# A change to a kernel

A Trainium2 kernel in raw Bass. Each change is traced through the code before it is run; then its result is given, and at the end why.

## The inputs

From the reference program:

~~~python
D_MODEL = 1024
BATCH = 1
SEQ = 256
DEPTH = 2
GRID_W = 64
CTX_LEN = 256
N_MOD = 9
D_FF = 2816
EPS = 1e-6
ROPE_BASE = 10000.0
RET_WIDTH = D_MODEL // 2
RET_HEADS = 4
RET_HEAD_DIM = RET_WIDTH // RET_HEADS
RET_CHUNK = 128
S5_WIDTH = D_MODEL - RET_WIDTH
S5_GROUP = 16
S5_GROUPS = S5_WIDTH // S5_GROUP
S5_STATE = 64
S5_DT_MIN = 0.001
S5_DT_MAX = 0.1
AB_IN_WIDTH = 4 * RET_WIDTH + S5_WIDTH
NA_HEADS = 16
NA_HEAD_DIM = D_MODEL // NA_HEADS
NA_KH_MAX = 8
NA_KW = 16
NA_QBLOCK_W = 16
NA_KSPAN_W = 2 * NA_KW
NEG_INF = -1e30
kernel_name = "hybrid_retention_s5_natten_macaron_dit"
~~~

The reference program's inputs, by name, type and shape:

~~~text
x: float32 [1, 256, 1024]
c: float32 [1, 1024]
ctx: float32 [1, 256, 1024]
c_ctx: float32 [1024]
w_mod: float32 [2, 1024, 9216]
b_mod: float32 [2, 9216]
norm_g: float32 [2, 3, 1024]
ffn_w1: float32 [2, 2, 1024, 5632]
ffn_w2: float32 [2, 2, 2816, 1024]
w_in_ab: float32 [1, 1024, 2560]
w_out_ab: float32 [1, 1024, 1024]
ret_decay_logit: float32 [1, 2, 4]
s5_lam_re: float32 [1, 2, 32, 64]
s5_lam_im: float32 [1, 2, 32, 64]
s5_log_dt: float32 [1, 2, 32]
s5_b_re: float32 [1, 2, 32, 64, 16]
s5_b_im: float32 [1, 2, 32, 64, 16]
s5_c_re: float32 [1, 2, 32, 16, 64]
s5_c_im: float32 [1, 2, 32, 16, 64]
s5_d: float32 [1, 512]
s5_glu_w: float32 [1, 512, 512]
s5_glu_b: float32 [1, 512]
na_w_qkv: float32 [1, 1024, 3072]
na_w_o: float32 [1, 1024, 1024]
na_rpb: float32 [1, 16, 15, 31]
final_g: float32 [1024]
~~~

## The kernel

This version passes the check below. Parts that the changes do not touch are left out, as marked.

~~~python
from contextlib import ExitStack
import numpy as np
import concourse.bass as bass
from concourse import mybir
F32 = mybir.dt.float32
F32R = mybir.dt.float32r
ALU = mybir.AluOpType
ACT = mybir.ActivationFunctionType
AX = mybir.AxisListType
P = 128
D = 1024
KT = D // P
NCTX = 256
NLAT = 256
T = NCTX + NLAT
# ... lines 16 to 35 left out
BASE, SIZE, ORDER = {}, {}, []
_n = 0
for _name, _count in SEGMENTS:
    BASE[_name], SIZE[_name] = _n, _count
    ORDER.append(_name)
    _n += _count
TILES = _n
MOD_BESIDE = {"ffn0.up0": (8, 2, 1, 5), "ffn0.down0": (18, 1, 0, 4), "ffn0.up1": (22, 2, 0, 5),
              "ffn1.up0": (32, 2, 1, 5), "ffn1.down0": (42, 1, 0, 4), "ffn1.up1": (46, 2, 0, 5),
              "ffn2.up0": (56, 2, 1, 5), "ffn2.down0": (66, 1, 0, 4), "ffn2.up1": (70, 2, 0, 1)}
MOD_LOADS = {}
_at = [0, 0]
for _name in ORDER:
    if _name in MOD_BESIDE:
        MOD_LOADS[_name] = tuple(_at)
# ... lines 51 to 56 stand in the diff
MAGIC = 1.5 * 2 ** 23
LN2_HI, LN2_LO = 0.693359375, -2.12194440e-4
TWO_PI = float(np.nextafter(np.float32(2 * np.pi), np.float32(0)))
# ... lines 60 to 91 left out
def weight_tiles(x):
    tiles = np.zeros((TILES, P, 2048), np.float32)
# ... lines 94 to 102 left out
    w_in = column_tiles(x["w_in_ab"][0], 256)
    put("s5_in", w_in[8:])
    put("ret_in", w_in[:8])
    put("glu", column_tiles(x["s5_glu_w"][0], 256))
    put("ab_out", column_tiles(x["w_out_ab"][0], 256))
    qkv = column_tiles(x["na_w_qkv"][0], 256)
    for n, segment in enumerate(("na_q", "na_k", "na_v")):
        put(segment, qkv[4 * n:4 * n + 4])
    put("na_out", column_tiles(x["na_w_o"][0], 256))
    return tiles
def laid_out(x):
    out = {"tiles": weight_tiles(x)}
    out["h"] = np.concatenate([x["ctx"][0], x["x"][0]]).T.reshape(KT, P, T).transpose(1, 0, 2)
    cond = np.stack([x["c_ctx"], x["c"][0]])
    out["cond"] = np.repeat(cond.reshape(1, 2 * D), P, 0)
    out["columns"] = np.concatenate(
# ... lines 119 to 124 stand in the diff
                      .reshape(KT, P, KT, 2 * P))
    def by_state(a):
        return a.reshape(2, 16, 2, 64).transpose(2, 3, 1, 0).reshape(P, 32)
    dt = np.repeat(x["s5_log_dt"][0][:, :, None], 64, 2)
    out["s5_rows"] = np.stack([by_state(a) for a in (x["s5_lam_re"][0], x["s5_lam_im"][0], dt)], 1).reshape(P, 96)
    skip = np.zeros((32, 16, 32), np.float32)
    skip[np.arange(32), :, np.arange(32)] = x["s5_d"][0].reshape(16, 32).T
    out["s5_skip"] = skip.reshape(32, 512)
    b = np.stack([x["s5_b_re"][0], x["s5_b_im"][0]]).reshape(2, 2, 16, 2, 64, 16)
    out["s5_b"] = b.transpose(3, 4, 0, 2, 1, 5).reshape(P, 1024)
    c = np.stack([x["s5_c_re"][0], x["s5_c_im"][0]]).reshape(2, 2, 16, 2, 16, 64)
    out["s5_c"] = c.transpose(3, 5, 0, 2, 1, 4).reshape(P, 1024)
    out["decay"] = np.repeat(x["ret_decay_logit"][0].reshape(1, 8), P, 0)
    p, hd, r, c = np.ogrid[0:P, 0:NH, 0:6, 0:GRID_W]
    at = hd * RELH * RELW + (5 - p // GRID_W + r) * RELW - 48 + p % GRID_W + c
    rpb = x["na_rpb"].reshape(-1)
# ... lines 141 to 146 stand in the diff
        def sbuf(name, shape, dt=F32, scope=ctx):
            return scope.enter_context(nc.sbuf_tensor(name, shape, dt))
        const = sbuf("const", [P, C_END])
# ... lines 150 to 159 left out
        w_raw = sbuf("w_raw", [P, 2, 2048])
        w_hi = sbuf("w_hi", [P, 2, 2048], F32R)
        w_lo = sbuf("w_lo", [P, 2, 2048], F32R)
# ... lines 163 to 171 left out
        sq = sbuf("sq", [P, 2, T])
        sq_acc = sbuf("sq_acc", [P, T])
        stat = sbuf("stat", [P, 2 * 2 * 2 * (P + 1)])
        scaled = sbuf("scaled", [P, 2, T])
        normed = sbuf("normed", [P, 2, T])
# ... lines 177 to 243 left out
        const_in, ident_in, columns_in, cond_in = sem("const_in"), sem("ident_in"), sem("columns_in"), sem("cond_in")
        set_done = sem("set_done")
        cond_ready = sem("cond_ready")
        w_in = [sem("w_in0"), sem("w_in1")]
        hi_ready, lo_ready = sem("hi_ready"), sem("lo_ready")
        pe_done = sem("pe_done")
        ps_free = [sem("ps_free0"), sem("ps_free1")]
        mod_in = [sem("mod_in0"), sem("mod_in1")]
        h_in = [sem(f"h_in{n}") for n in range(KT // 2)]
        start_in = [sem(f"start_in{n}") for n in range(KT)]
        start_even, start_hi, start_lo = sem("start_even"), sem("start_hi"), sem("start_lo")
        start_product, start_copied, start_turned = sem("start_product"), sem("start_copied"), sem("start_turned")
        start_gain = sem("start_gain")
        mod_summed, mod_ready = sem("mod_summed"), sem("mod_ready")
        sil_ready, g_split = sem("sil_ready"), sem("g_split")
        sq_ready, sq_summed = sem("sq_ready"), sem("sq_summed")
        total_ready, std_ready = sem("total_ready"), sem("std_ready")
        rstd_ready, rstd_spread = sem("rstd_ready"), sem("rstd_spread")
        scaled_ready, a_hi_ready = sem("scaled_ready"), sem("a_hi_ready")
        a_ready, gain_ready = sem("a_ready"), sem("gain_ready")
        half_done, h_half, sq_part, half_summed = sem("half_done"), sem("h_half"), sem("sq_part"), sem("half_summed")
        open_hi, open_lo = sem("open_hi"), sem("open_lo")
        g_hi_ready, normed_lat = sem("g_hi_ready"), sem("normed_lat")
        dve_chain = sem("dve_chain")
        final_ready = sem("final_ready")
        s5_sem = {n: sem("s5_" + n) for n in (
# ... lines 270 to 272 left out
        ret_sem = {n: sem("ret_" + n) for n in (
            "loads", "gam_in", "qk", "swapped", "rope", "gam", "exp1", "slope", "least", "cross", "exp2", "mask", "s", "p", "o",
            "osq", "kept", "gated", "sum", "std", "rstd", "spread", "mixed", "cast", "mix", "y_split", "ymix")}
        na_sem = {n: sem("na_" + n) for n in (
# ... lines 277 to 282 stand in the diff
        FFN_AT = [slice(t0, T) for t0 in FFN_T0[:3]] + [LAST_AT]
        NORM_T0 = (0, 0, 0, 0, 0, NCTX, NCTX)
        AFTER_NORM = ("ffn0.up0", "s5_in", "ffn1.up0", "ffn2.up0", "na_k", "ffn3.up0")
        def width(segment):
            if "down" in segment:
                return BLOCKS[int(segment[-1])] * P
            return 4 * 256 if segment == "glu" else 2048
        def g_base(segment):
            return 22 * int(segment[3]) + (BLOCKS[0] if segment.endswith("1") else 0)
        def segment_of(n):
            for s in ORDER:
                if BASE[s] <= n < BASE[s] + SIZE[s]:
# ... lines 295 to 326 left out
        prob = [scaled[:, 0], scaled[:, 1], normed[:, 0], normed[:, 1]]
        decay_of = [sq[:]] + [decay[:, n] for n in range(3)]
        cross_of = [prod[:, 0:512]] + [cross[:, n] for n in range(3)]
        ahead = [scaled[:, 0], scaled[:, 1], normed[:, 0], normed[:, 1]]
        hsq = [sq[:, 0], sq[:, 1], normed[:, 0], normed[:, 1]]
# ... lines 332 to 334 left out
        def early(value, n):
            return isinstance(value, int) and value < n
        def mod_at(segment, it, slot):
            first, per, begin, count = MOD_BESIDE.get(segment, (0, 0, 0, 0))
            if slot >= per or early(it, begin):
                return None
# ... lines 341 to 346 stand in the diff
            return j // 2, j % 2, 2 * (j % 2)
        def q_(name):
# ... lines 349 to 366 left out
        def mixer_loads(sp, segment):
            if segment == "ffn0.down0":
                sp.dma_start(pt[:, 0:3, :].rearrange("p a c -> p (a c)"), i["s5_rows"]).then_inc(s5_sem["rows"], 16)
                sp.dma_start(lgam, i["decay"]).then_inc(ret_sem["gam_in"], 16)
            if segment == "ret_in":
                sp.wait_ge(pe_done, BASE["s5_in"])
                sp.dma_start(lag[:], i["lags"]).then_inc(ret_sem["loads"], 16)
                sp.wait_ge(s5_sem["b"], 2)
                sp.dma_start(skip[:].rearrange("p q c -> p (q c)"), i["s5_skip"]).then_inc(s5_sem["skip"], 16)
            if segment == "ffn1.up0":
                sp.wait_ge(ret_sem["ymix"], 4)
                sp.dma_start(cond[:].rearrange("p v c -> p (v c)"), i["cond"]).then_inc(cond_in, 16)
            if segment in BIAS_BESIDE:
                sp.wait_ge(pe_done, BASE["na_k"])
                n = 8 * BIAS_BESIDE.index(segment)
                sp.dma_start(bias[:, n:n + 8].rearrange("p h r c -> p (h r c)"), i["na_bias"][:, n * 384:(n + 8) * 384]
                             ).then_inc(na_sem["bias"], 16)
        @block.sync
        def _(sp):
            def fetch_mod(segment, it, slot):
                u = mod_at(segment, it, slot)
                if u is None:
                    return
                per, begin = MOD_BESIDE[segment][1:3]
                sp.wait_ge(mod_ready, u if per == 1 or early(it, begin + 1) else u - 1)
                src = i["w_mod"][bass.ds(u, 1)].rearrange("a p c -> (a p) c")
                sp.dma_start(mod_raw[:, slot].rearrange("p a c -> p (a c)"), src).then_inc(mod_in[slot], 16)
            def fetch_weights(n, size, slot):
                if not early(n, 2):
# ... lines 396 to 404 stand in the diff
                        fetch_weights(n + 1, width(segment), 1 - slot)
# ... lines 406 to 411 stand in the diff
            sp.dma_start(columns[:], i["columns"]).then_inc(columns_in, 16)
            for n in range(KT // 2):
                sp.dma_start(h[:, 2 * n:2 * n + 2, :].rearrange("p k t -> p (k t)"),
                             i["h"][:, 2 * n:2 * n + 2, :].rearrange("p k t -> p (k t)")).then_inc(h_in[n], 16)
            sp.dma_start(const[:, C_IDENT:C_IDENT + P], i["const"][:, C_IDENT:C_IDENT + P]).then_inc(ident_in, 16)
# ... lines 417 to 422 left out
                fetch_start(m)
            sp.dma_start(const[:, P:C_END], i["const"][:, P:C_END]).then_inc(const_in, 16)
# ... lines 425 to 430 stand in the diff
                    sp.wait_ge(mod_ready, FIRST_UNITS)
                if segment == "ffn0.down1":
# ... lines 433 to 440 stand in the diff
            for k in range(KT):
                sp.wait_ge(final_ready, k + 1)
                sp.dma_start(out[k], out_t[:, k, :]).then_inc(out_stored, 16)
# ... lines 444 to 454 stand in the diff
                def finish(it, slot):
                    act.wait_ge(pe_done, BASE[segment] + 2 * it + slot + 1)
                    nc.scalar.activation(sil[:, slot, t0:T], ps[slot][:, 0, t0:T], ACT.Silu).then_inc(sil_ready, 1)
                    act.wait_ge(ps_free[slot], BASE[segment] // 2 + it + 1)
                    g = g_hi[:, bass.ds(2 * it + slot, 1), FFN_AT[int(segment[3])]].rearrange("p a t -> p (a t)")
                    nc.scalar.activation(g, gated[:, slot, t0:T], ACT.Copy).then_inc(g_hi_ready, 1)
                def body(it, last):
                    for slot in range(2):
# ... lines 463 to 468 stand in the diff
                    finish(0, 1)
# ... lines 470 to 476 stand in the diff
                t0 = NORM_T0[k_norm]
                per = 1 if "down" in last_h_tile(k_norm) else 2
# ... lines 479 to 484 left out
                nc.scalar.activation(sq[:, slot, t0:T], h[:, bass.ds(k, 1), t0:T].rearrange("p a t -> p (a t)"),
                                     ACT.Square).then_inc(sq_ready, 1)
            def down(segment):
                nxt = segment_of(BASE[segment] + SIZE[segment])
                k_norm = NORM_BESIDE.get(segment)
                tiles = SIZE[segment]
                def step(t, slot, first=False):
                    if segment == "ab_out" and t == 0:
                        pass
                    elif not (isinstance(t, int) and t == tiles - 1):
                        split_hi(BASE[segment] + t + 1, width(segment), 1 - slot)
                    elif nxt:
                        split_hi(BASE[segment] + t + 1, width(nxt), 0)
                    if k_norm and not first:
                        if "down" in segment:
                            square(k_norm, t - 1, 1 - slot)
                        else:
# ... lines 502 to 517 stand in the diff
                        prepare(0)
                else:
                    for t in range(tiles):
                        step(t, t % 2, t == 0)
            def halved_norm(k_norm):
                n = BASE[AFTER_NORM[k_norm]]
                last = range(norm_first(k_norm), KT)
                def square_half(k, half):
# ... lines 526 to 531 left out
                    ins = nc.scalar.activation(sq[:, k % 2, b:e], h[:, k, b:e], ACT.Square)
# ... lines 533 to 542 left out
                nc.scalar.activation(warm[:], eps[:], ACT.Sqrt)
                for k in last:
                    square_half(k, 0)
                root(0)
                for k in range(3):
                    high(k, 0)
                act.wait_ge(w_in[1], 8 * (n + 2))
                act.wait_ge(pe_done, n)
                nc.scalar.activation(w_hi[:, 1, 0:1024], w_raw[:, 1, 0:1024], ACT.Copy).then_inc(open_hi, 1)
                for k in last:
                    square_half(k, 1)
                high(3, 0)
                nc.scalar.activation(w_hi[:, 1, 1024:2048], w_raw[:, 1, 1024:2048], ACT.Copy).then_inc(hi_ready, 1)
# ... lines 556 to 577 left out
            def begin():
                def start_rows(m):
# ... lines 580 to 582 left out
                    nc.scalar.activation(start_row[:, m % 2, :], bank[m % 2][:, 0:2 * P], ACT.Copy).then_inc(start_copied, 1)
# ... lines 584 to 588 left out
                for n in range(KT // 2):
# ... lines 590 to 592 left out
                    nc.scalar.activation(scaled[:, n % 2, :], h[:, 2 * n, :], ACT.Square).then_inc(start_even, 1)
# ... lines 594 to 596 left out
                act.wait_ge(w_in[0], 16)
                nc.scalar.activation(w_hi[:, 0, 0:512], w_raw[:, 0, 0:512], ACT.Copy).then_inc(start_hi, 1)
                nc.scalar.activation(w_hi[:, 0, 512:2048], w_raw[:, 0, 512:2048], ACT.Copy).then_inc(hi_ready, 1)
# ... lines 600 to 627 left out
                    nc.scalar.activation(lg[2], lg[1], ACT.Ln, bias=ones[:, 0:1]).then_inc(ret_sem["exp1"], 1)
            def mixer0():
                S, R = s5_sem, ret_sem
# ... lines 631 to 638 stand in the diff
                            ins = nc.scalar.activation(
                                us[32 * s:32 * s + 32, 8 * j + q:8 * j + q + 5:4, :],
                                ps[j][32 * q:32 * q + 32, :, s::4], ACT.Copy)
                    ins.then_inc(S["us_act"], 1)
                def evacuate(j):
                    n = base + j
                    act.wait_ge(pe_done, n + 1)
                    p = ps[j % 2]
                    if j < 4:
                        nc.scalar.activation(qk[:, 2 * j:2 * j + 2, :], p[:, :, :], ACT.Copy).then_inc(R["qk"], 1)
                    elif j < 6:
                        nc.scalar.activation(vtok[:, :, (j - 4) * 256:(j - 3) * 256],
                                             p.rearrange("p a (b c) -> p (a b) c", b=2), ACT.Copy).then_inc(ps_free[j % 2], 1)
# ... lines 652 to 688 left out
                def turned(pair):
                    act.wait_ge(S["turned"], pair + 1)
                    nc.scalar.activation(vt[:, pair % 2].rearrange("p a b -> p (a b)"), bank[1 + pair % 2][:],
                                         ACT.Copy).then_inc(S["vt"], 1)
                def kernel_rows(pair):
# ... lines 694 to 697 left out
                    for s in range(4):
                        at = 224 * ql + 32 * (3 - s)
                        ins = nc.scalar.activation(kt[32 * s:32 * s + 32, b % 2, ql, :], ps_sum[0:32, at:at + P], ACT.Copy)
# ... lines 701 to 706 left out
                                                   bank[0][32 * t:32 * t + 32, q * P:(q + 1) * P], ACT.Gelu_apprx_tanh)
                    ins.then_inc(S["gelu"], 1)
                angles(0)
# ... lines 710 to 716 stand in the diff
                turned(1)
                def slopes(hd):
                    act.wait_ge(R["loads"], 16)
                    act.wait_ge(R["gam"], 2)
                    act.wait_ge(S["v" if hd == 0 else "y"], 16)
                    nc.scalar.activation(decay_of[hd][:, 0, :], lag[:], ACT.Copy, scale=lg[4][:, 4 + hd:5 + hd]).then_inc(R["slope"], 1)
# ... lines 723 to 728 left out
                def keep(hd):
                    act.wait_ge(R["o"], hd + 1)
                    nc.scalar.activation(hsq[hd], ps_sum[:], ACT.Square).then_inc(R["osq"], 1)
                    nc.scalar.activation(heads[:, hd, :], ps_sum[:], ACT.Copy).then_inc(R["kept"], 1)
                def sigmoids(j):
                    act.wait_ge(pe_done, BASE["glu"] + j + 1)
# ... lines 735 to 738 left out
                for b in range(8):
                    if b:
# ... lines 741 to 747 stand in the diff
                        turned(2 * b + 2)
                        turned(2 * b + 3)
# ... lines 750 to 780 left out
                for hd in range(4):
                    act.wait_ge(R["mixed"], hd + 1)
                    nc.scalar.activation(a_hi[:, 4 + hd, :], heads[:, hd, :], ACT.Copy).then_inc(R["cast"], 1)
                down("ab_out")
            def mixer1():
                N = na_sem
                norm(4)
                for segment in ("na_k", "na_q", "na_v"):
                    for j in range(4):
# ... lines 790 to 792 left out
                        act.wait_ge(pe_done, n + 1)
# ... lines 794 to 815 left out
                def copy_turned(j):
# ... lines 817 to 820 left out
                    nc.scalar.activation(prob_t[:, at:at + 2, :], ps[1][:, :, :], ACT.Copy).then_inc(N["copied"], 1)
                def high(tile):
                    act.wait_ge(N["o"], 4 * tile + 4)
                    nc.scalar.activation(
                        a_hi[:, tile, LAST_AT].rearrange("p (r c) -> p r c", c=GRID_W),
                        bank[tile % 2][:, 0:NLAT].rearrange("p (r c) -> p r c", c=GRID_W)[:, :, ::-1],
                        ACT.Copy).then_inc(N["hi"], 1)
# ... lines 828 to 849 left out
        def _(dve):
            chain = [0]
            def link(ins):
# ... lines 853 to 862 stand in the diff
                    c, v = n // 2, n % 2
                    if between and n == 2:
# ... lines 865 to 870 left out
                at = bass.ds(2 * u, 2)
# ... lines 872 to 882 left out
            def up(segment):
                t0 = FFN_T0[int(segment[3])]
                opens = segment in AFTER_NORM
# ... lines 886 to 889 left out
                def low(j, slot):
                    dve.wait_ge(g_hi_ready, g_base(segment) + j + 1)
                    hi, lo = [x[:, bass.ds(j, 1), FFN_AT[int(segment[3])]].rearrange("p a t -> p (a t)") for x in (g_hi, g_lo)]
                    nc.vector.tensor_tensor(lo, gated[:, slot, t0:T], hi.bitcast(F32), ALU.subtract).then_inc(g_split, 1)
                def body(it, last):
                    for slot in range(2):
                        nxt = width(segment) if not (last and slot) else width(segment_of(BASE[segment] + SIZE[segment]))
                        def between():
                            if not early(2 * it + slot, 1):
                                low(2 * it + slot - 1, 1 - slot)
# ... lines 900 to 905 stand in the diff
                    low(0, 0)
                    gating(0, 1)
                else:
# ... lines 909 to 915 stand in the diff
            def residual(n, slot, at, pair, t0, gated_by=gate):
                dve.wait_ge(pe_done, n + 1)
                for m in range(pair):
                    for half, b, e in halves(t0):
                        ins = nc.vector.scalar_tensor_tensor(
                            h[:, bass.ds(at + m, 1), b:e].rearrange("p a t -> p (a t)"),
                            ps[slot][:, m, b:e], gated_by[:, half, bass.ds(at + m, 1)],
                            h[:, bass.ds(at + m, 1), b:e].rearrange("p a t -> p (a t)"), ALU.mult, ALU.add)
                ins.then_inc(ps_free[slot], 1)
            def down(segment):
# ... lines 926 to 932 left out
                nxt = segment_of(BASE[segment] + SIZE[segment])
                def body(it, last):
                    for slot in range(2):
                        n = BASE[segment] + 2 * it + slot
                        def between():
                            if not (last and slot):
                                split_lo(n + 1, width(segment), 1 - slot)
                            elif nxt:
                                split_lo(n + 1, width(nxt), 1 - slot)
                        mod_beside(segment, it, slot, between)
                        if segment == "ffn0.down1" and 2 * it + slot < KT - 1:
                            prepare(2 * it + slot + 1)
                        if segment == "ffn0.down0" and last and slot:
# ... lines 946 to 951 stand in the diff
                else:
                    with dve.Fori(0, SIZE[segment] // 2 - 1) as it:
                        body(it, False)
                body(SIZE[segment] // 2 - 1, True)
            def halved_norm(k_norm):
# ... lines 957 to 965 left out
                def root_mean_half(half):
# ... lines 967 to 970 left out
                    parts = bank[half][:, 0:12].rearrange("p (n t) -> p t n", t=4)
# ... lines 972 to 975 left out
                def scale(k, half):
                    b, e = HALVES[half][1:]
                    if k >= 4:
                        dve.wait_ge(a_ready, made(k_norm, k - 4, half))
                    nc.vector.scalar_tensor_tensor(ahead[k % 4][:, b:e], h[:, k, b:e], gain[:, half, k:k + 1],
                                                   bank[half][:, b:e], ALU.mult, ALU.mult).then_inc(scaled_ready, 1)
                def low(k, half):
                    b, e = HALVES[half][1:]
                    dve.wait_ge(a_hi_ready, made(k_norm, k, half))
                    nc.vector.scalar_tensor_tensor(a_lo[:, k, b:e], ahead[k % 4][:, b:e],
                                                   modv[:, col(k_norm, 0) + k, half:half + 1],
                                                   a_hi[:, k, b:e].bitcast(F32), ALU.add, ALU.subtract).then_inc(a_ready, 1)
# ... lines 988 to 1002 left out
                dve.wait_ge(pe_done, n)
# ... lines 1004 to 1007 left out
                nc.vector.tensor_tensor(w_lo[:, 1, 0:1024], w_raw[:, 1, 0:1024], w_hi[:, 1, 0:1024].bitcast(F32),
                                        ALU.subtract).then_inc(open_lo, 1)
                low(3, 0)
                root_mean_half(1)
                dve.wait_ge(hi_ready, n + 2)
                nc.vector.tensor_tensor(w_lo[:, 1, 1024:2048], w_raw[:, 1, 1024:2048], w_hi[:, 1, 1024:2048].bitcast(F32),
                                        ALU.subtract).then_inc(lo_ready, 1)
# ... lines 1015 to 1021 left out
            def norm(k_norm):
# ... lines 1023 to 1034 left out
                def scale(k):
                    if k >= 4:
                        dve.wait_ge(a_ready, KT * PART_BASE[k_norm] + k - 3)
# ... lines 1038 to 1044 left out
                for k in range(KT):
                    dve.wait_ge(a_hi_ready, KT * PART_BASE[k_norm] + k + 1)
                    nc.vector.scalar_tensor_tensor(a_lo[:, k, LAST_AT], ahead[k % 4][:, NCTX:T],
                                                   modv[:, col(k_norm, 0) + k, 1:2],
                                                   a_hi[:, k, LAST_AT].bitcast(F32), ALU.add, ALU.subtract).then_inc(a_ready, 1)
# ... lines 1050 to 1053 left out
            def begin():
                def scale(k):
                    nc.vector.tensor_tensor(scaled[:, k % 2, :], h[:, k, :], ps_sum[:], ALU.mult).then_inc(scaled_ready, 1)
                for n in range(KT // 2):
# ... lines 1058 to 1062 left out
                    nc.vector.tensor_tensor(sq[:, n % 2, :], scaled[:, n % 2, :], normed[:, n % 2, :], ALU.add).then_inc(sq_ready, 2)
                root_mean(0)
                dve.wait_ge(start_hi, 1)
                nc.vector.tensor_tensor(w_lo[:, 0, 0:512], w_raw[:, 0, 0:512], w_hi[:, 0, 0:512].bitcast(F32),
                                        ALU.subtract).then_inc(start_lo, 1)
# ... lines 1068 to 1071 left out
                for k in range(KT):
# ... lines 1073 to 1084 left out
                    nc.vector.tensor_tensor(a_lo[:, k, :], normed[:, k % 2, :], a_hi[:, k, :].bitcast(F32),
                                            ALU.subtract).then_inc(a_ready, 1)
                    if k < KT - 2:
                        scale(k + 2)
                    if k == 0:
                        dve.wait_ge(hi_ready, 1)
                        nc.vector.tensor_tensor(w_lo[:, 0, 512:2048], w_raw[:, 0, 512:2048], w_hi[:, 0, 512:2048].bitcast(F32),
                                                ALU.subtract).then_inc(lo_ready, 1)
                    if k == 1:
                        split_lo(1, 2048, 1)
            def root_mean(k_norm):
                t0 = NORM_T0[k_norm]
                dve.wait_ge(sq_summed, KT * (k_norm + 1))
                parts = ps_sum[:, 0:4 * (3 if k_norm else KT // 2)].rearrange("p (n t) -> p t n", t=4)
                nc.vector.tensor_reduce(total[:, t0 // P:], parts[:, t0 // P:], AX.X, ALU.add).then_inc(total_ready, 1)
# ... lines 1100 to 1214 left out
            def mixer0():
                S, R = s5_sem, ret_sem
                mul, add, sub = ALU.mult, ALU.add, ALU.subtract
                base = BASE["ret_in"]
                norm(1)
                for j in range(2):
                    dve.wait_ge(pe_done, BASE["s5_in"] + j + 1)
# ... lines 1222 to 1229 stand in the diff
                    ins.then_inc(ps_free[j], 1)
                def build_w(b):
# ... lines 1232 to 1299 left out
                        nc.vector.tensor_tensor(x, x, p, add).then_inc(R["rope"] if m == 0 else ps_free[j % 2], 1)
                dve.wait_ge(S["pads"], 1)
# ... lines 1302 to 1315 stand in the diff
                        fraction(b + 1)
                        build_c(b + 1)
# ... lines 1318 to 1345 left out
                def y_mix(j):
                    dve.wait_ge(ps_free[j], (BASE["glu"] + j) // 2 + 1)
# ... lines 1348 to 1354 left out
                dve.wait_ge(pe_done, BASE["glu"])
# ... lines 1356 to 1378 left out
                dve.wait_ge(pe_done, BASE["glu"] + 2)
# ... lines 1380 to 1404 left out
            def mixer1():
# ... lines 1406 to 1426 left out
                def scale_probs(j):
# ... lines 1428 to 1431 left out
                    for n in range(2):
                        nc.vector.tensor_scalar(prob[at + n], prob[at + n], recip[:, 2 * j + n:2 * j + n + 1], None,
                                                ALU.mult).then_inc(N["scaled"], 1)
                def low(tile):
                    dve.wait_ge(N["hi"], tile + 1)
                    nc.vector.tensor_tensor(
# ... lines 1438 to 1440 left out
                        ALU.subtract).then_inc(N["mix"], 1)
# ... lines 1442 to 1474 left out
        def _(pool):
            def add_squares(k_norm):
                t0 = NORM_T0[k_norm]
                pool.wait_ge(sq_summed, KT * k_norm)
                for k in range(1, KT - 2):
# ... lines 1480 to 1482 left out
                    nc.gpsimd.tensor_tensor(sq_acc[:, t0:T], sq[:, 0, t0:T] if k == 1 else sq_acc[:, t0:T],
                                            sq[:, k % 2, t0:T], ALU.add).then_inc(sq_summed, 2 if k == 1 else 1)
            def mixer0():
# ... lines 1486 to 1490 left out
                pool.wait_ge(pe_done, BASE["s5_in"])
# ... lines 1492 to 1507 left out
        def _(pe):
# ... lines 1509 to 1516 left out
            def up(segment):
                t0 = FFN_T0[int(segment[3])]
                def body(it):
                    for slot in range(2):
                        pe.wait_ge(lo_ready, BASE[segment] + 2 * it + slot + 1)
                        pe.wait_ge(ps_free[slot], BASE[segment] // 2 + it)
                        w = [x[:, slot].rearrange("p (k h f) -> p k h f", k=KT, h=2) for x in (w_hi, w_lo)]
                        for k in range(KT):
                            for m in range(2):
                                mm = three(ps[slot][:, m, t0:T], [x[:, k, m] for x in w],
                                           (a_hi[:, k, FFN_AT[int(segment[3])]], a_lo[:, k, FFN_AT[int(segment[3])]]),
                                           k == 0, k == KT - 1)
                        mm.then_inc(pe_done, 1)
                opens = segment in AFTER_NORM
# ... lines 1531 to 1536 left out
            def down(segment):
# ... lines 1538 to 1540 left out
                def tile(it, slot):
                    pe.wait_ge(lo_ready, BASE[segment] + 2 * it + slot + 1)
# ... lines 1543 to 1550 left out
                    mm.then_inc(pe_done, 1)
                its = SIZE[segment] // 2
# ... lines 1553 to 1560 left out
            def close(k_norm, K, pair, weights, rows):
# ... lines 1562 to 1569 left out
                pe.wait_ge(lo_ready, n + 1)
# ... lines 1571 to 1586 left out
                if first == KT - 1:
                    half_sums(sq[:, 0], 1, 1).then_inc(sq_summed, 1)
                part(range(5, 6), 1)
                spread_half(k_norm, 0)
                part(range(6, K), 1).then_inc(pe_done, 1)
# ... lines 1592 to 1602 left out
            def halved_opening(k_norm):
                n = BASE[AFTER_NORM[k_norm]]
                def unit(slot, k, b, e, half):
# ... lines 1606 to 1608 left out
                    for m in range(2):
                        lo = (lambda: pe.wait_ge(a_ready, made(k_norm, k, half))) if slot == 0 and m == 0 else None
                        mm = three(ps[slot][:, m, b:e], [x[:, k, m] for x in w], (a_hi[:, k, b:e], a_lo[:, k, b:e]),
                                   k == 0 and half == 0, k == KT - 1, lo)
                    if k == KT - 1:
                        mm.then_inc(pe_done, 1)
                pe.wait_ge(lo_ready, n + 1)
# ... lines 1616 to 1619 left out
                for k in range(norm_first(k_norm), KT):
                    half_sums(sq[:, k % 2], k - KT + 3, 1).then_inc(sq_summed, 1)
# ... lines 1622 to 1631 left out
                for slot, k in ((0, 4), (0, 5), (0, 6), (0, 7), (1, 4), (1, 5), (1, 6), (1, 7)):
                    if (slot, k) == (1, 4):
                        pe.wait_ge(lo_ready, n + 2)
                    unit(slot, k, 0, T, 1)
            def norm(k_norm):
# ... lines 1637 to 1639 left out
                for k in (KT - 2, KT - 1):
                    pe.wait_ge(sq_ready, KT * k_norm + k + 1)
                    sums(sq[:, k % 2], k - KT + 3, t0).then_inc(sq_summed, 1)
# ... lines 1643 to 1647 left out
            def begin():
# ... lines 1649 to 1664 left out
                def first_products(slot, k):
                    if slot == 0:
                        if k == 0:
                            pe.wait_ge(start_lo, 1)
                        if k == 2:
                            pe.wait_ge(lo_ready, 1)
                        pe.wait_ge(a_hi_ready, k + 1)
                    elif k == 0:
                        pe.wait_ge(lo_ready, 2)
# ... lines 1674 to 1677 left out
                    if slot == 0:
                        pe.wait_ge(a_ready, k + 1)
                    for m in range(2):
                        mm = pe.matmul(ps[slot][:, m, :], w[0][:, k, m], a_lo[:, k, :], start=False, stop=(k == KT - 1))
                    if k == KT - 1:
                        mm.then_inc(pe_done, 1)
                pe.wait_ge(set_done, 6)
                pe.wait_ge(cond_ready, 1)
                for n in range(KT // 2):
                    pe.wait_ge(sq_ready, 2 * n + 2)
                    sums(sq[:, n % 2], n, 0).then_inc(sq_summed, 2)
# ... lines 1689 to 1710 left out
            def opening(k_norm):
# ... lines 1712 to 1715 left out
                for slot, k in order:
                    if k == 0:
                        pe.wait_ge(lo_ready, n + slot + 1)
# ... lines 1719 to 1722 left out
                    w = [x[:, slot].rearrange("p (k h f) -> p k h f", k=KT, h=2) for x in (w_hi, w_lo)]
                    for m in range(2):
                        lo = (lambda: pe.wait_ge(a_ready, KT * PART_BASE[k_norm] + k + 1)) if slot == 0 and m == 0 else None
                        mm = three(ps[slot][:, m, t0:T], [x[:, k, m] for x in w],
                                   (a_hi[:, k, LAST_AT], a_lo[:, k, LAST_AT]), k == 0, k == KT - 1, lo)
                    if k == KT - 1:
                        mm.then_inc(pe_done, 1)
            def mixer0():
# ... lines 1731 to 1733 left out
                    return x.rearrange("p n c -> p (n c)")
                def in_scan_order(x, d):
                    return x.rearrange("p (b j) -> p b j", b=2)[:, :, ::-1] if d else x
# ... lines 1737 to 1743 stand in the diff
                        for t in ((0, 1, 2), (3,))[part]:
                            o = ps[slot][:, t // 2, (t % 2) * 256:(t % 2) * 256 + 256]
# ... lines 1746 to 1748 left out
                    else:
                        w = [x[:, slot].rearrange("p (k m f) -> p k m f", k=KT, m=2) for x in (w_hi, w_lo)]
# ... lines 1751 to 1754 left out
                    if part == 1:
                        mm.then_inc(pe_done, 1)
# ... lines 1757 to 1851 left out
                def glu_tile(j):
                    n = BASE["glu"] + j
                    pe.wait_ge(lo_ready, n + 1)
# ... lines 1855 to 1859 left out
                    mm.then_inc(pe_done, 1)
                def out_tile(j, ks):
                    n = BASE["ab_out"] + j
                    pe.wait_ge(lo_ready, n + 1)
# ... lines 1864 to 1873 left out
                    if k == 3:
                        mm.then_inc(pe_done, 1)
                for b in range(8):
# ... lines 1877 to 1887 left out
                    else:
                        for n in (6, 7):
                            pe.wait_ge(ps_free[n % 2], (BASE["ret_in"] + n) // 2 + 1)
# ... lines 1891 to 1913 left out
                pe.wait_ge(ps_free[1], (BASE["glu"] + 1) // 2 + 1)
# ... lines 1915 to 1927 left out
            def pair_tile_from(segment, j):
                n, slot = BASE[segment] + j, j % 2
                pe.wait_ge(lo_ready, n + 1)
# ... lines 1931 to 1936 left out
                mm.then_inc(pe_done, 1)
            def pair_tile(segment, j, K, at, before=None, t0=0, rows=None):
                n, slot = BASE[segment] + j, j % 2
                pe.wait_ge(lo_ready, n + 1)
# ... lines 1941 to 1949 left out
                mm.then_inc(pe_done, 1)
            def value_tile(segment, j):
                n, slot = BASE[segment] + j, j % 2
                pe.wait_ge(lo_ready, n + 1)
# ... lines 1954 to 1960 left out
                mm.then_inc(pe_done, 1)
            def mixer1():
# ... lines 1963 to 1980 left out
                def turn_probs(j):
# ... lines 1982 to 1984 left out
                    for n in range(2):
                        pe.wait_ge(N["scaled"], 2 * j + n + 1)
# ... lines 1987 to 2042 left out
~~~

## The check

Each version is built for the chip and then run in the instruction-level simulator with its race detector on. The run must end, and the outputs must be finite and agree with the reference within bounds. A version can fail by a data race, a semaphore race, a deadlock, NaN or inf, wrong values, a read of memory that it has not written, or a refusal by the build. The simulator fills memory that was never written with NaN and refuses most reads of bytes that still belong to an earlier tile.

## Change 1, to the kernel above

~~~diff
--- before.py
+++ after.py
@@ -51,6 +51,7 @@
         for _slot in range(MOD_BESIDE[_name][1]):
             _at[_slot] += MOD_BESIDE[_name][3]
 BIAS_BESIDE = ("na_q", "na_v")
+PIECES = 16
 C_BIAS, C_GAIN, C_GLU, C_COND = 0, 2 * CHUNKS, 2 * CHUNKS + 56, 2 * CHUNKS + 60
 C_PICK = C_COND + 2 * KT
 COLUMNS = C_PICK + 2
@@ -119,6 +120,8 @@
         [by_partition(x["b_mod"]), by_partition(x["norm_g"]), by_partition(x["final_g"]), by_partition(x["s5_glu_b"]),
          cond.reshape(2, KT, P).transpose(2, 1, 0).reshape(P, 2 * KT),
          (np.arange(P)[:, None] % 32 == np.arange(2)).astype(np.float32)], 1)
+    out["split"] = (out["tiles"][BASE["ret_in"]:BASE["ret_in"] + 8].reshape(8, P, 2, 1024).transpose(0, 2, 1, 3)
+                    .reshape(PIECES, P, 1024))
     out["w_mod"] = (x["w_mod"].transpose(0, 2, 1).reshape(UNITS_MOD, 2, P, D).transpose(0, 2, 1, 3)
                     .reshape(UNITS_MOD, P, 2 * D))
     out["w_start"] = (x["w_mod"][0][:, 0:2 * D].reshape(KT, P, 2, KT, P).transpose(3, 1, 0, 2, 4)
@@ -141,6 +144,7 @@
     out["na_bias"] = rpb[np.clip(at, 0, rpb.size - 1)].reshape(P, NH * 6 * GRID_W)
     return {n: np.ascontiguousarray(a) for n, a in out.items()}
 def program(nc, i, out):
+    parts = nc.dram_tensor("parts", (PIECES, 2, P, 1024), F32R, kind="Internal").ap()
     with ExitStack() as ctx:
         def sem(name):
             return ctx.enter_context(nc.semaphore(name))
@@ -277,6 +281,8 @@
             "bias", "masked", "s", "added", "max", "exp", "recip", "scaled", "turned", "copied", "o",
             "hi", "mix")}
         out_stored = sem("out_stored")
+        piece_in, piece_hi, piece_lo, piece_stored = sem("piece_in"), sem("piece_hi"), sem("piece_lo"), sem("piece_stored")
+        parts_in = [sem("parts_in0"), sem("parts_in1")]
         NORM_OF = (0, 2, 3, 5)
         FFN_T0 = (0, 0, 0, NCTX)
         LAST_AT = slice(112, 112 + NLAT)
@@ -341,6 +347,15 @@
             if begin + count < SIZE[segment] // 2 and not early(it, begin + count):
                 return None
             return first + per * (it - begin) + slot if begin else first + per * it + slot
+        def piece_at(segment, it, slot):
+            if segment == "ffn0.up0" and not early(it, 1):
+                return 2 * it + slot - 2
+            if segment == "ffn0.down0" and not (isinstance(it, int) and it == 3):
+                return 2 * it + slot + 10
+            return None
+        piece_raw = scaled[:].rearrange("p s t -> p (s t)")
+        piece_high = normed[:].rearrange("p s t -> p (s t)").bitcast(F32R)
+        piece_low = sq[:].rearrange("p s t -> p (s t)").bitcast(F32R)
         score_bank = [ps_all[:, 0:2, :], banks[:, 2:4, :]]
         PAIRS = UNITS // 2
         def pair_of(j):
@@ -396,9 +411,37 @@
                     sp.wait_ge(lo_ready, n - 1)
                 src = i["tiles"][bass.ds(n, 1), :, 0:size].rearrange("a p c -> (a p) c")
                 sp.dma_start(w_raw[:, slot, 0:size], src).then_inc(w_in[slot], 16)
+            def store_piece(p):
+                sp.wait_ge(piece_hi, p + 1)
+                sp.dma_start(parts[bass.ds(p, 1), 0].rearrange("a p c -> (a p) c"), piece_high.bitcast(F32R)).then_inc(piece_stored, 16)
+                sp.wait_ge(piece_lo, p + 1)
+                sp.dma_start(parts[bass.ds(p, 1), 1].rearrange("a p c -> (a p) c"), piece_low).then_inc(piece_stored, 16)
+            def load_piece(p):
+                if early(p, 1):
+                    sp.wait_ge(a_ready, KT)
+                src = i["split"][bass.ds(p, 1)].rearrange("a p c -> (a p) c")
+                sp.dma_start(piece_raw, src).then_inc(piece_in, 16)
+            def fetch_parts(j):
+                sp.wait_ge(pe_done, BASE["ret_in"] + j - 1)
+                sp.dma_start(w_hi[:, j % 2].rearrange("p (a c) -> p a c", a=2),
+                             parts[2 * j:2 * j + 2, 0].rearrange("a p c -> p a c")).then_inc(parts_in[j % 2], 16)
+                sp.dma_start(w_lo[:, j % 2].rearrange("p (a c) -> p a c", a=2),
+                             parts[2 * j:2 * j + 2, 1].rearrange("a p c -> p a c")).then_inc(w_in[j % 2], 16)
+            def retention_input():
+                for j in range(2):
+                    sp.wait_ge(lo_ready, BASE["ret_in"] - 1 + j)
+                    sp.dma_start(w_raw[:, j, 0:width("glu")], i["tiles"][BASE["glu"] + j, :, 0:width("glu")]).then_inc(w_in[j], 16)
+                for j in range(1, 8):
+                    fetch_parts(j)
             def body(segment, it, last):
                 for slot in range(2):
                     n = BASE[segment] + 2 * it + slot
+                    if segment == "s5_in" and slot == 1:
+                        sp.wait_ge(piece_stored, 32 * PIECES)
+                        fetch_parts(0)
+                        continue
+                    if segment == "glu" and slot == 0:
+                        continue
                     if early(n, 1):
                         pass
                     elif not (last and slot):
@@ -406,6 +449,13 @@
                     elif segment_of(BASE[segment] + SIZE[segment]):
                         fetch_weights(n + 1, width(segment_of(BASE[segment] + SIZE[segment])), 0)
                     fetch_mod(segment, it, slot)
+                    p = piece_at(segment, it, slot)
+                    if p is not None:
+                        if not early(p, 1):
+                            store_piece(p - 1)
+                        load_piece(p)
+                    elif segment == "ffn0.down0" and slot == 0:
+                        store_piece(PIECES - 1)
             def fetch_start(m):
                 sp.dma_start(start_w[:, m].rearrange("p k c -> p (k c)"), i["w_start"][m].rearrange("p k c -> p (k c)")
                              ).then_inc(start_in[m], 16)
@@ -425,6 +475,9 @@
             sp.dma_start(cond[:].rearrange("p v c -> p (v c)"), i["cond"]).then_inc(cond_in, 16)
             for segment in ORDER:
                 mixer_loads(sp, segment)
+                if segment == "ret_in":
+                    retention_input()
+                    continue
                 its = SIZE[segment] // 2
                 body(segment, 0, its == 1)
                 if segment == "ffn0.up0":
@@ -433,8 +486,10 @@
                     sp.wait_ge(mod_ready, 32)
                     sp.dma_start(b_raw[:].rearrange("p n c k -> p (n c k)"), i["s5_b"]).then_inc(s5_sem["loads"], 16)
                     sp.dma_start(c_in[:].rearrange("p n c k -> p (n c k)"), i["s5_c"]).then_inc(s5_sem["loads"], 16)
+                if segment == "ffn0.up0":
+                    body(segment, 1, False)
                 if its > 2:
-                    with sp.Fori(1, its - 1) as it:
+                    with sp.Fori(2 if segment == "ffn0.up0" else 1, its - 1) as it:
                         body(segment, it, False)
                 if its > 1:
                     body(segment, its - 1, True)
@@ -444,11 +499,19 @@
             sp.wait_ge(out_stored, 16 * KT)
         @block.scalar
         def _(act):
-            def split_hi(n, size, slot):
+            def split_hi(n, size, slot, count=1):
                 act.wait_ge(w_in[slot], 8 * (n + 2 - slot))
                 if not early(n, 2):
                     act.wait_ge(pe_done, n - 1)
-                nc.scalar.activation(w_hi[:, slot, 0:size], w_raw[:, slot, 0:size], ACT.Copy).then_inc(hi_ready, 1)
+                nc.scalar.activation(w_hi[:, slot, 0:size], w_raw[:, slot, 0:size], ACT.Copy).then_inc(hi_ready, count)
+            def piece_to_high(p):
+                if p is not None:
+                    act.wait_ge(piece_in, 16 * (p + 1))
+                    if early(p, 1):
+                        act.wait_ge(a_ready, KT)
+                    else:
+                        act.wait_ge(piece_stored, 32 * p)
+                    nc.scalar.activation(piece_high, piece_raw, ACT.Copy).then_inc(piece_hi, 1)
             def up(segment):
                 t0 = FFN_T0[int(segment[3])]
                 opens = segment in AFTER_NORM
@@ -463,6 +526,7 @@
                         nxt = width(segment) if not (last and slot) else width(segment_of(BASE[segment] + SIZE[segment]))
                         split_hi(BASE[segment] + 2 * it + slot + 1, nxt, 1 - slot)
                         finish(it, slot)
+                        piece_to_high(piece_at(segment, it, slot))
                 if opens:
                     split_hi(BASE[segment] + 2, width(segment), 0)
                     finish(0, 0)
@@ -470,7 +534,9 @@
                     if segment in ("ffn0.up0", "ffn1.up0"):
                         act.wait_ge(cond_in, 16 if segment == "ffn0.up0" else 32)
                         nc.scalar.activation(cond[:], cond[:], ACT.Silu).then_inc(cond_ready, 1)
-                with act.Fori(1 if opens else 0, SIZE[segment] // 2 - 1) as it:
+                if segment == "ffn0.up0":
+                    body(1, False)
+                with act.Fori(2 if segment == "ffn0.up0" else 1 if opens else 0, SIZE[segment] // 2 - 1) as it:
                     body(it, False)
                 body(SIZE[segment] // 2 - 1, True)
             def square(k_norm, k, slot):
@@ -502,16 +568,19 @@
                             for m in range(2):
                                 square(k_norm, 2 * t - 2 + m, m)
                 if segment == "ffn0.down1":
+                    act.wait_ge(piece_stored, 32 * PIECES)
                     for t in range(tiles):
                         step(t, t % 2, t == 0)
                         if t < tiles - 1:
                             prepare(t + 1)
                 elif "down" in segment:
-                    step(0, 0, True)
-                    step(1, 1)
+                    for slot in range(2):
+                        step(slot, slot, slot == 0)
+                        piece_to_high(piece_at(segment, 0, slot))
                     with act.Fori(1, tiles // 2 - 1) as it:
                         for slot in range(2):
                             step(2 * it + slot, slot)
+                            piece_to_high(piece_at(segment, it, slot))
                     step(tiles - 2, 0)
                     step(tiles - 1, 1)
                     if segment == "ffn0.down0":
@@ -631,8 +700,6 @@
                 base = BASE["ret_in"]
                 norm(1)
                 for j in range(2):
-                    if j == 0:
-                        split_hi(BASE["ret_in"], 2048, 0)
                     act.wait_ge(pe_done, BASE["s5_in"] + j + 1)
                     for q in range(0, 2):
                         for s in range(4):
@@ -710,7 +777,6 @@
                 present_outputs(0)
                 scan_rates(0)
                 scan_rates(1)
-                split_hi(base + 1, 2048, 1)
                 sines(0)
                 evacuate(0)
                 turned(0)
@@ -741,7 +807,8 @@
                         gelu(2 * b - 1)
                     kernel_rows(2 * b)
                     kernel_rows(2 * b + 1)
-                    split_hi(base + b + 2, 2048 if b < 6 else width("glu"), b % 2)
+                    if b >= 6:
+                        split_hi(base + b + 2, width("glu"), b % 2, 9 if b == 6 else 1)
                     if b < 7:
                         angles(b + 1)
                         present_outputs(b + 1)
@@ -853,10 +920,16 @@
                 chain[0] += 1
                 ins.then_inc(dve_chain, 1)
                 dve.wait_ge(dve_chain, chain[0])
-            def split_lo(n, size, slot):
+            def split_lo(n, size, slot, count=1):
                 dve.wait_ge(hi_ready, n + 1)
                 nc.vector.tensor_tensor(w_lo[:, slot, 0:size], w_raw[:, slot, 0:size],
-                                        w_hi[:, slot, 0:size].bitcast(F32), ALU.subtract).then_inc(lo_ready, 1)
+                                        w_hi[:, slot, 0:size].bitcast(F32), ALU.subtract).then_inc(lo_ready, count)
+            def piece_to_low(p):
+                if p is not None:
+                    dve.wait_ge(piece_hi, p + 1)
+                    if not early(p, 1):
+                        dve.wait_ge(piece_stored, 32 * p)
+                    nc.vector.tensor_tensor(piece_low, piece_raw, piece_high.bitcast(F32), ALU.subtract).then_inc(piece_lo, 1)
             def mod_unit(u, raw, junk, acc, between=None):
                 done = 4 * (u - FIRST_UNITS)
                 for n in range(4):
@@ -900,6 +973,7 @@
                             split_lo(BASE[segment] + 2 * it + slot + 1, nxt, 1 - slot)
                         mod_beside(segment, it, slot, between)
                         gating(it, slot)
+                        piece_to_low(piece_at(segment, it, slot))
                 if opens:
                     split_lo(BASE[segment] + 2, width(segment), 0)
                     gating(0, 0)
@@ -909,7 +983,9 @@
                     body(0, False)
                 if segment in ("ffn0.up0", "ffn1.up0"):
                     dve.wait_ge(cond_ready, 2 if segment == "ffn0.up0" else 3)
-                with dve.Fori(1, SIZE[segment] // 2 - 1) as it:
+                if segment == "ffn0.up0":
+                    body(1, False)
+                with dve.Fori(2 if segment == "ffn0.up0" else 1, SIZE[segment] // 2 - 1) as it:
                     body(it, False)
                 body(SIZE[segment] // 2 - 1, True)
                 low(SIZE[segment] - 1, 1)
@@ -946,6 +1022,7 @@
                             prepare(0)
                         if not (last and slot and closing(segment)):
                             residual(n, slot, 2 * it + slot, 1, FFN_T0[f])
+                        piece_to_low(piece_at(segment, it, slot))
                 if segment == "ffn0.down1":
                     for it in range(SIZE[segment] // 2 - 1):
                         body(it, False)
@@ -1222,8 +1299,6 @@
                     for q in range(2, 4):
                         for s in range(4):
                             if q == 3 and s == 3:
-                                if j == 0:
-                                    split_lo(BASE["ret_in"], 2048, 0)
                                 dve.wait_ge(S["us_act"], j + 1)
                             ins = nc.vector.tensor_copy(us[32 * s:32 * s + 32, 8 * j + q:8 * j + q + 5:4, :],
                                                         ps[j][32 * q:32 * q + 32, :, s::4])
@@ -1302,14 +1377,13 @@
                 build_w(0)
                 fraction(0)
                 build_c(0)
-                split_lo(base + 1, 2048, 1)
                 for b in range(8):
                     rotate(2 * b)
                     turn_back(2 * b)
                     if b < 7:
                         build_w(b + 1)
-                    if b < 7:
-                        split_lo(base + b + 2, 2048 if b < 6 else width("glu"), b % 2)
+                    if b == 6:
+                        split_lo(base + 8, width("glu"), 0, 9)
                     rotate(2 * b + 1)
                     turn_back(2 * b + 1)
                     if b < 7:
@@ -1737,7 +1811,8 @@
                 def input_tile(j, part):
                     n, slot = BASE["ret_in"] + j, j % 2
                     if part == 0:
-                        pe.wait_ge(lo_ready, n + 1)
+                        pe.wait_ge(parts_in[slot], 16 * (j // 2 + 1))
+                        pe.wait_ge(w_in[slot], 8 * (n + 2 - slot))
                         pe.wait_ge(ps_free[slot], n // 2)
                     if j in (4, 5):
                         w = [x[:, slot].rearrange("p (k f) -> p k f", k=KT) for x in (w_hi, w_lo)]
~~~

### Trace

1. The hunks, in order:
 - `PIECES = 16`; a host input `split` [16, P, 1024] built from the ret_in tiles; a DRAM tensor `parts` [16, 2, P, 1024] in F32R.
 - Semaphores `piece_in/hi/lo/stored` and `parts_in[0..1]`.
 - `piece_at`, and aliases of `scaled` (raw), `normed` (high) and `sq` (low).
 - SP: `store_piece`, `load_piece`, `fetch_parts`, `retention_input`; body exceptions for s5_in slot 1 and glu slot 0; trip 1 of ffn0.up0 peeled.
 - ACT: `split_hi` with a count, `piece_to_high`, a peeled trip, a wait on `piece_stored` in ffn0.down1, ret_in splits removed, glu split kept with count 9.
 - DVE: the same pattern for `split_lo` and `piece_to_low`.
 - PE: `input_tile` waits on `parts_in[slot]` and `w_in[slot]` in place of `lo_ready`.

2. Are exactly 16 pieces made? `MOD_BESIDE` gives ffn0.up0 units 8 to 17 over five trips starting at 1, which fits six trips. In up0, trips 1 to 5 give `2*it+slot-2` = 0..9. In down0 (8 tiles, 4 trips), trips 0 to 2 give 10..15, and integer trip 3 gives None. SP then takes the `elif` at slot 0 and runs `store_piece(15)`. Every piece is stored once, so `piece_stored` ends at 32*16 = 512.

3. Is each staging buffer reused safely? Before loading p, SP runs `store_piece(p - 1)`, which waits for `piece_hi >= p` and `piece_lo >= p`, so both readers of raw p-1 are done. ACT writes high p after `piece_stored >= 32*p`, meaning both stores of each earlier piece have fully landed. The low store waited for `piece_lo`, so DVE's read of the old high is also covered. DVE has the same wait before it writes low. At p = 0 the load and ACT wait for `a_ready >= KT`, after the opening norm's last read of `normed`. DVE waits for `piece_hi >= 1`, which follows. Two DMAs share `piece_stored`, but the waits on ACT and SP take the total of everything issued, so the Trainium skill's warning about a shared DMA semaphore is respected by them. Any uses of these buffers by `prepare` and `mod_unit` would lie in omitted lines.

4. Does the peeled trip 1 deadlock? With integer it = 1, `early(it, begin + 1)` is true, so `fetch_mod` slot 1 waits for `mod_ready >= 9` where it used to wait for 8. Unit 8 is finished by DVE in body (1, 0). Its data and weight tile 3 were requested in SP's body (1, 0). That wait is met. Likewise, in body n SP waits for a piece that ACT and DVE process in body n-1, whose load and weights SP already issued. No cycle appears. Trips are 1, then 2..4, then 5, on SP, ACT and DVE alike.

5. Operands: raw, high and low are each [P, 1024], from [P, 2, 512]. The stores are F32R to F32R, so no cast is asked of the SP queue. `fetch_parts` moves two [P, 1024] halves into a [P, 2, 1024] view. `split` separates the 2048 columns in the same order, so piece 2j+a lands in half a. The layout closes.

6. Are `parts` written before they are read? In s5_in slot 1, SP runs `sp.wait_ge(piece_stored, 32 * PIECES)` and then `fetch_parts(0)`. That covers all of DRAM `parts`. `fetch_parts(0)` waits for `pe_done >= B-1`, with B = BASE["ret_in"], so s5_in tile 0 has released slot 0 of `w_hi` and `w_lo`. `fetch_parts(j)` waits for B+j-1, which frees tile j-2's slot. These writes are ordered against the earlier readers.

7. Counts of hi_ready and lo_ready: both stand at B after s5_in. The glu tile 0 splits add 9, reaching B+9. glu wants n+1 = B+9. The jump matches eight removed splits plus one.

8. Now `w_in`. Each slot has received B/2 completions by the end of s5_in (B is even, from the slot parity). For slot 0, SP issues in this order: `fetch_parts(0)` low (+16); glu tile 0 into `w_raw[:, 0]` (+16); then the lows of parts 2, 4, 6. For slot 1: glu tile 1 into `w_raw[:, 1]` (+16); then the lows of parts 1, 3, 5, 7. The totals are B/2+5 completions in each. glu splits wait for 8*(B+10) = 16*(B/2+5) in slot 0 and 8*(B+9+1) = 16*(B/2+5) in slot 1. The totals agree; the intermediate values need testing.

9. Which increment meets PE's wait for tile 0? `pe.wait_ge(w_in[slot], 8 * (n + 2 - slot))` with n = B gives 16*(B/2+1). SP issues the low part of tile 0, then the small mixer loads, then the glu raw load after `sp.wait_ge(lo_ready, BASE["ret_in"] - 1)`. That wait is met by the split of s5_in tile 0 and says nothing about the low part or PE. Both DMAs can be in flight on `w_in[0]`, and either can supply the 16. The Trainium skill's page on DMA says completion is not FIFO per issuing engine, and that two DMAs in flight on one semaphore can fill each other's count. So the wait can pass with `w_lo[:, 0]` incomplete.

10. Is tile 1 better? n = B+1 gives 8*(B+2) = 16*(B/2+1). The first completion on `w_in[1]` beyond B/2 comes from glu tile 1's raw load, issued before `fetch_parts(1)`. The wait is thus met by the wrong load even if the queue were in order. `parts_in[1]` covers only the `w_hi` DMA, which is issued before the `w_lo` DMA. Nothing left orders PE's read of `w_lo[:, 1]` after its DMA.

11. Middle and last trips: tile 2 wants B/2+2, already given by part 0 and glu 0. Tile 7 wants 8*(B+8) = 16*(B/2+4), already given by glu 1 and parts 1, 3, 5. Every tile from 1 on is one load short. PE's removed `lo_ready` wait was the one that used to order this.

12. After ret_in: SP skips glu slot 0, since both glu tiles are loaded, and slot 1 fetches ab_out tile 0 after `lo_ready >= B+9`. The raw slot is free by then. No further fault is seen.

13. Ranking: the piece pipeline and DRAM round trip close. The fault is `w_in[slot]` shared between the glu raw load and the low-part loads without a wait between them. It is met first at ret_in tile 0, where two unordered increments can meet the same wait. A data race on `w_lo` follows from tile 1. The forecast is a semaphore race, with the data race as the near alternative.

Verdict before the run: it fails with a semaphore race (chance of passing: 4 in 100).

### Result

The version was refused by the build.

~~~text
ValueError: only gpsimd can initiate dmas that cast (dtypes that differ, or float32r to float32r), but attempted to cast in_=AP(tensor=SBTensorHandle(name='normed', shape=VecI64([128, 2, 512]), dtype=dt.float32r, base_partition=0, manual_sbuf_range=None, manual_base_name=None, donated_from=None), offset=0, ap=[[1024, 128], [1, 1024]], const_val=None, runtime_checks=(), dep_tracking_offset=None) to out=AP(tensor=DRamTensorHandle(name='parts', shape=VecI64([16, 2, 128, 1024]), dtype=dt.float32r, base_partition=0, manual_sbuf_range=None, manual_base_name=None, donated_from=None), offset=0, ap=[[1024, 128], [1, 1024]], const_val=None, runtime_checks=(), dep_tracking_offset=None)
  line 399, in program: @block.sync
  line 490, in _: body(segment, 1, False)
  line 455, in body: store_piece(p - 1)
  line 416, in store_piece: sp.dma_start(parts[bass.ds(p, 1), 0].rearrange("a p c -> (a p) c"), piece_high.bitcast(F32R)).then_inc(piece_stored, 16)
~~~

## Why change 1 failed

Another version passed the same check. Against the failing version (the hunks that bear on the fault; 3 others are left out):

~~~diff
--- before.py
+++ after.py
@@ -144,7 +144,7 @@
     out["na_bias"] = rpb[np.clip(at, 0, rpb.size - 1)].reshape(P, NH * 6 * GRID_W)
     return {n: np.ascontiguousarray(a) for n, a in out.items()}
 def program(nc, i, out):
-    parts = nc.dram_tensor("parts", (PIECES, 2, P, 1024), F32R, kind="Internal").ap()
+    parts = nc.dram_tensor("parts", (PIECES, 2, P, 1024), F32, kind="Internal").ap()
     with ExitStack() as ctx:
         def sem(name):
             return ctx.enter_context(nc.semaphore(name))
@@ -413,9 +413,9 @@
                 sp.dma_start(w_raw[:, slot, 0:size], src).then_inc(w_in[slot], 16)
             def store_piece(p):
                 sp.wait_ge(piece_hi, p + 1)
-                sp.dma_start(parts[bass.ds(p, 1), 0].rearrange("a p c -> (a p) c"), piece_high.bitcast(F32R)).then_inc(piece_stored, 16)
+                sp.dma_start(parts[bass.ds(p, 1), 0].rearrange("a p c -> (a p) c"), piece_high.bitcast(F32)).then_inc(piece_stored, 16)
                 sp.wait_ge(piece_lo, p + 1)
-                sp.dma_start(parts[bass.ds(p, 1), 1].rearrange("a p c -> (a p) c"), piece_low).then_inc(piece_stored, 16)
+                sp.dma_start(parts[bass.ds(p, 1), 1].rearrange("a p c -> (a p) c"), piece_low.bitcast(F32)).then_inc(piece_stored, 16)
             def load_piece(p):
                 if early(p, 1):
                     sp.wait_ge(a_ready, KT)
@@ -423,16 +423,17 @@
                 sp.dma_start(piece_raw, src).then_inc(piece_in, 16)
             def fetch_parts(j):
                 sp.wait_ge(pe_done, BASE["ret_in"] + j - 1)
-                sp.dma_start(w_hi[:, j % 2].rearrange("p (a c) -> p a c", a=2),
+                sp.dma_start(w_hi[:, j % 2].bitcast(F32).rearrange("p (a c) -> p a c", a=2),
                              parts[2 * j:2 * j + 2, 0].rearrange("a p c -> p a c")).then_inc(parts_in[j % 2], 16)
-                sp.dma_start(w_lo[:, j % 2].rearrange("p (a c) -> p a c", a=2),
-                             parts[2 * j:2 * j + 2, 1].rearrange("a p c -> p a c")).then_inc(w_in[j % 2], 16)
+                sp.dma_start(w_lo[:, j % 2].bitcast(F32).rearrange("p (a c) -> p a c", a=2),
+                             parts[2 * j:2 * j + 2, 1].rearrange("a p c -> p a c")).then_inc(parts_in[j % 2], 16)
             def retention_input():
-                for j in range(2):
-                    sp.wait_ge(lo_ready, BASE["ret_in"] - 1 + j)
-                    sp.dma_start(w_raw[:, j, 0:width("glu")], i["tiles"][BASE["glu"] + j, :, 0:width("glu")]).then_inc(w_in[j], 16)
                 for j in range(1, 8):
                     fetch_parts(j)
+                    if j <= 2:
+                        sp.wait_ge(lo_ready, BASE["ret_in"])
+                        sp.dma_start(w_raw[:, j - 1, 0:width("glu")], i["tiles"][BASE["glu"] + j - 1, :, 0:width("glu")]
+                                     ).then_inc(w_in[j - 1], 16)
             def body(segment, it, last):
                 for slot in range(2):
                     n = BASE[segment] + 2 * it + slot
@@ -1811,8 +1814,7 @@
                 def input_tile(j, part):
                     n, slot = BASE["ret_in"] + j, j % 2
                     if part == 0:
-                        pe.wait_ge(parts_in[slot], 16 * (j // 2 + 1))
-                        pe.wait_ge(w_in[slot], 8 * (n + 2 - slot))
+                        pe.wait_ge(parts_in[slot], 32 * (j // 2 + 1))
                         pe.wait_ge(ps_free[slot], n // 2)
                     if j in (4, 5):
                         w = [x[:, slot].rearrange("p (k f) -> p k f", k=KT) for x in (w_hi, w_lo)]
~~~

`parts` is declared `F32R`, and `piece_high` is a `normed` view bitcast to `F32R`. SP then issues `sp.dma_start(parts[bass.ds(p, 1), 0]..., piece_high.bitcast(F32R))`. The message states the rule: only gpsimd may start a DMA that casts, and float32r to float32r counts as a cast. The Trainium skill's page on DMA agrees: a float32r source is read as float32, so a float32r destination always casts, and casting belongs to the GpSimd queue.

The first such DMA is built in the peeled `body(segment, 1, False)`. Slot 0 gives piece 0 and stores nothing. Slot 1 gives piece 1 and calls `store_piece(0)`, whose first DMA is refused. The `piece_low` store and both loads in `fetch_parts` have the same dtypes and would be refused in turn.

The repair declares `parts` as `F32`, stores `piece_high.bitcast(F32)` and `piece_low.bitcast(F32)`, and loads into `w_hi` and `w_lo` bitcast to `F32`. All four DMAs become plain float32 copies of the same bytes. This cures the fault: no cast is requested any more, and the splits still write through `F32R` views.

On a chip. The build refuses this version, so no program exists and nothing reaches a chip.

The trace in hindsight. Step 5 went wrong: "The stores are F32R to F32R, so no cast is asked of the SP queue." It assumed that equal dtypes mean no cast. The printed `F32R` on `parts` and on both piece views, issued from `sp`, together with the DMA page's sentence on float32r, settled it before the run.

The semaphore fault of steps 9 to 11 is supported by the printed waits, recounted: tile 1 needs 16*(B/2+1) on `w_in[1]`, which the glu raw load alone supplies. It was not run, and the build refusal comes before it. The passing version does not have it: both halves increment `parts_in[j % 2]`, PE waits for `32 * (j // 2 + 1)`, and the glu raw loads alone use `w_in` in that phase. Step 13 therefore ranked a run-time fault first because step 5 had closed the build check.

To carry over. When a change adds DMAs on float32r tensors, check the destination dtype and the issuing engine: float32r to float32r counts as a cast and only gpsimd may issue it, so a plain byte copy from SP must not have a float32r destination; float32 views on both sides, as in the repair, avoid the cast.
